# A change to a kernel

A Trainium2 kernel in raw Bass. Each change is traced through the code before it is run; then its result is given, and at the end why.

## The inputs

From the reference program:

~~~python
D_MODEL = 1024
BATCH = 1
SEQ = 512
DEPTH = 1
N_META = 16
BLOCK_Q = 128
EPS = 1e-6
NEG_INF = -1e30
SSM_WIDTH = D_MODEL // 2
SSM_GROUP = 16
SSM_GROUPS = SSM_WIDTH // SSM_GROUP
SSM_STATE = 64
DT_MIN = 1e-3
DT_MAX = 1e-1
ATT_HEADS = 4
QK_DIM = 64
V_DIM = 2 * QK_DIM
ATT_WIDTH = ATT_HEADS * V_DIM
QK_COLS = ATT_HEADS * 2 * QK_DIM
IN_COLS = SSM_WIDTH + 2 * QK_COLS + ATT_WIDTH + 2 * D_MODEL
SPLITS = (SSM_WIDTH,
          SSM_WIDTH + QK_COLS,
          SSM_WIDTH + 2 * QK_COLS,
          SSM_WIDTH + 2 * QK_COLS + ATT_WIDTH,
          SSM_WIDTH + 2 * QK_COLS + ATT_WIDTH + D_MODEL)
D_FF = ((8 * D_MODEL // 3 + 127) // 128) * 128
CONV_W = 3
DEPTH_2 = 2
CHUNK = 64
D_MIX = D_MODEL
GROUP_W = D_MIX // 4
NORM_EPS = 1e-6
MASK_VALUE = -1e30
GATE_FLOOR = 1e-20
A_KERNEL = 31
B_HEADS = 4
B_DK = GROUP_W // B_HEADS
B_DV = GROUP_W // B_HEADS
C_HEADS = 4
C_HEADDIM = GROUP_W // C_HEADS
C_GROUPS = 2
C_STATE = 128
C_CONV = 4
D_HEADS = 4
D_Q_RANK = 256
def setup_inputs(seed=0):
    out = dict(first_inputs(seed))
    for name, value in second_inputs(seed + 1).items():
        if name != "x":
            out[name + "_2"] = value
    return out
def setup_inputs(seed=0):
    import zlib
    import numpy as np
    out = dict(_drawn_inputs(seed))
    spreads = {}
    factors = {'ssm_a_re': 8.0,
     'ssm_a_im': 2.803,
     'ssm_log_dt': 2.808,
     'ssm_b_re': 3.942,
     'ssm_b_im': 3.935,
     'ssm_c_re': 3.981,
     'ssm_c_im': 3.941,
     'ssm_glu_b': 8.0,
     'q_norm_g': 4.218,
     'k_norm_g': 4.335,
     'subln_g': 3.981,
     'conv_b': 6.959,
     'post_norm_g_2': 3.042,
     'a_dw_b_2': 4.817,
     'a_ln_g_2': 8.0,
     'a_ln_b_2': 8.0,
     'a_pw_b_2': 5.95,
     'b_norm_g_2': 6.365,
     'c_norm_g_2': 3.848,
     'd_qa_g_2': 8.0,
     'd_kva_g_2': 8.0}
    for name, (base, spread) in spreads.items():
        noise = np.random.default_rng([zlib.crc32(name.encode()), seed]).standard_normal(out[name].shape)
        drawn = base * np.exp(spread * noise) if base else spread * noise
        out[name] = jnp.asarray(drawn.astype(out[name].dtype))
    for name, factor in factors.items():
        out[name] = (out[name] * factor).astype(out[name].dtype)
    return out
~~~

## The kernel

This version passes the check below. Parts that the changes do not touch are left out, as marked.

~~~python
from contextlib import ExitStack
import numpy as np
import concourse.bass as bass
from concourse import mybir
F32 = mybir.dt.float32
I32 = mybir.dt.int32
ACT = mybir.ActivationFunctionType
ALU = mybir.AluOpType
AX = mybir.AxisListType
P = 128
D = 1024
KD = D // P
NMETA = 16
SEQ = 512
T = SEQ + NMETA
H = T // 2
WSLOTS = 4
EPS = 1e-6
NFF = 22
FF0 = 12 + 4 + 16 + 2 + 8 + 8
# ... lines 21 to 34 left out
VEC2 = [("pre", 8), ("post", 8), ("dww", 2 * (TAPS + 1)), ("dwb", 2), ("lng", 2), ("lnb", 2), ("pwb", 2), ("lbl", 4),
        ("bng", 2), ("ccw", 24), ("ccb", 6), ("dtb", 1), ("alog", 1), ("dsk", 2), ("cng", 2), ("qag", 2), ("kvg", 1), ("isl", 1)]
CONSTS = [("ident", P), ("ones", P), ("pair64", P), ("mult", 28), ("lvl", 256), ("dist", T), ("mlamask", SEQ), ("causal", P),
# ... lines 38 to 47 left out
PHASE1 = ["u0", "u1", "u2", "u3", "q0", "q1", "nq0", "q2", "nq1", "q3", "nq2", "k0", "nq3", "tr0", "tr1", "tr2", "tr3",
# ... lines 49 to 56 left out
SWQ, SWR, SWK, SWV, SWP = 0, 768, 1024, 1280, 1536
WO = 4
UP1 = WO + NFF
def product_order():
    order = [(0, x) for x in (0, 3, 1, 2, 4, 5, 6)] + [(1, x) for x in range(7)]
    order += [(i, x) for i in (2, 3) for x in (0, 1, 2, 5, 6)] + [(2, 3), ("n", 0), (2, 4), (3, 3), (3, 4)]
    order += [(4, 0), (5, 0), ("n", 1), (4, 1), (5, 1)] + [(i, x) for i in (4, 5) for x in (4, 3, 2, 5, 6)]
    return order + [(i, x) for i in range(6, UP1 + 4) for x in range(7)]
def numbered(keys):
# ... lines 66 to 75 stand in the diff
    def __call__(self, name, add=1):
        self.base[name] = self.base.get(name, 0) + add
        return self.now(name)
    def now(self, name):
        return self.sems[name], self.base.get(name, 0)
def build(nc, a, out):
    with ExitStack() as ctx:
        def sb(name, shape, dt=F32):
            return ctx.enter_context(nc.sbuf_tensor(name, shape, dt))
        SEMS = {}
# ... lines 86 to 89 left out
        for b in range(8):
            sem(f"ba{b}")
# ... lines 92 to 100 left out
        for k in range(WSLOTS):
            sem(f"w_ready{k}")
            sem(f"w_free{k}")
        for name in ("par_in", "cst_in", "sc_far", "g_full", "ones_in", "eps_ready", "v_zero", "v_ready", "v_part", "o_turned", "v_fold", "s5_dt", "ys_gelu",
                     "out_done", "dve_step", "act_step", "pool_step", "sq_ready", "rms_root", "hn_ready", "s5_x", "s5_ph",
# ... lines 106 to 113 left out
        ring = sb("ring", [P, WSLOTS, 1024])
        X = sb("X", [P, KD, T])
        HN = sb("HN", [P, KD, T])
        R = sb("R", [P, T])
# ... lines 118 to 122 left out
        def c(name, lo=0, n=None, rows=P):
            s, e = CC[name]
            return cst[0:rows, s + lo:e if n is None else s + lo + n]
# ... lines 126 to 147 left out
        SS = cut(2 * 4 * (NB4 + 1), 2, 4, NB4 + 1)
# ... lines 149 to 151 left out
        COS = sb("COS", [P, SEQ])
        SIN = sb("SIN", [P, SEQ])
# ... lines 154 to 175 left out
        epsc = sb("epsc", [P, 4])
# ... lines 177 to 187 left out
        SA = cut(2 * 4 * 512, 2, 4, 512)
# ... lines 189 to 191 left out
        UU = cut(2 * 257, 2, 257)
# ... lines 193 to 195 left out
        UW = cut(4 * 257, 4, 257)
# ... lines 197 to 201 left out
        KH = NFF // 2
# ... lines 203 to 213 left out
        XK = X[:, :, NMETA:T]
        SW = V[:].rearrange("p a b -> p (a b)")[:, 0:NSW]
        PAR2 = V[:].rearrange("p a b -> p (a b)")[:, NSW:NSW + LAYERS * NV2].rearrange("p (l c) -> p l c", l=LAYERS)
        def v2(l, name, k=0, m=1, rows=P):
            s_ = V2[name][0] + k
            return PAR2[0:rows, l, s_:s_ + m]
# ... lines 220 to 272 left out
        HF = [slice(0, 256), slice(256, 512)]
        def bank(b):
            return PS[b // 2][:, b % 2, :]
# ... lines 276 to 283 left out
        def _(sp):
            n = Tally("sp", sp, SEMS)
            head = 3 * P + 28
            sp.dma_start(cst[:, 0:head], a["cst"][:, 0:head]).then_inc(SEMS["ones_in"], 16)
# ... lines 288 to 291 left out
            def load(k):
                if k >= WSLOTS:
                    sp.wait_ge(*n(f"w_free{k % WSLOTS}"))
                sp.dma_start(ring[:, k % WSLOTS, :], w[k]).then_inc(SEMS[f"w_ready{k % WSLOTS}"], 16)
# ... lines 296 to 300 left out
            sp.dma_start(cst[:, head:], a["cst"][:, head:]).then_inc(SEMS["cst_in"], 16)
# ... lines 302 to 309 left out
            for h, q in enumerate(HF):
                for t in range(KD):
                    sp.wait_ge(SEMS["x2"], (LAYERS - 1) * 2 * KD + h * KD + t + 1)
                    sp.dma_start(out[t][:, q], XK[:, t, q]).then_inc(SEMS["out_done"], 16)
            sp.wait_ge(SEMS["out_done"], 2 * 16 * KD)
        @block.tensor
        def _(pe):
# ... lines 317 to 320 left out
            def put(p, counted=True):
                pe.wait_ge(*n.now(f"free{p}"))
                if counted:
                    n.base[f"free{p}"] = n.base.get(f"free{p}", 0) + 1
            def slot(k):
                pe.wait_ge(*n(f"w_ready{k}", 16))
            def freed(ins, k):
                ins.then_inc(SEMS[f"w_free{k}"], 1)
            def norm_sum():
                put(0, False)
                for k in (0, 1, 2, 3, KD - 1):
                    if k < 4:
                        pe.wait_ge(*n("sq_ready"))
                    else:
                        pe.wait_ge(*n("sq_sum"))
# ... lines 336 to 420 left out
            over = {(0, 1): 3, (4, 1): 0, (4, 2): 1, (KD - 1, 2): 2}
# ... lines 422 to 452 left out
            def gate_half(k, h):
                if h == 0:
                    slot(k % 4)
                pe.wait_ge(*n.now(f"g_free{h}"))
# ... lines 457 to 534 left out
            for h in range(2):
                pe.wait_ge(*n.now(f"g_free{h}"))
# ... lines 537 to 578 left out
            def bank_free(at):
# ... lines 580 to 588 left out
                elif old[1] in (0, 3):
                    pe.wait_ge(SEMS["snap"], KEPT[old])
                else:
                    pe.wait_ge(SEMS["ff_u"], READ[old])
            half = [slice(14 + 257 * h, 271 + 257 * h) for h in range(2)]
            def product(i, x):
                at = AT[i, x]
                k = FF0 + 2 * (i - WO)
                sa, sv, s_ = k % WSLOTS, (k + 1) % WSLOTS, SA[:, i % 2]
                left = (ring[:, sa, 0:512], ring[:, sa, 512:1024], s_[:, 1], s_[:, 0], s_[:, 3], s_[:, 2], ring[:, sv, 512:1024])[x]
                rows = PJ[:, 12:20, :] if i < WO else HN[:, :, :]
                lo, hi = ([rows[:, r:r + 4, q] for q in half] for r in (0, 4))
# ... lines 601 to 610 left out
                over = []
                if at == 0:
                    over = [(FF0 - 2 * WO - 1) % WSLOTS]
                elif ORDER[at - 1][1] == 6:
                    k0 = FF0 + 2 * (ORDER[at - 1][0] - WO)
                    over = [(k0 + 1) % WSLOTS, k0 % WSLOTS]
                bank_free(at)
                for b in range(4):
                    if i == WO and x in (0, 1, 4):
                        pe.wait_ge(SEMS["hn_ready"], hn0 + {0: 1, 1: 5, 4: 9}[x] + b)
                    ins = mm(PS[at % 8 // 2][:, at % 2, 0:257], left[:, b * P:b * P + P], right[:, b, :], start=(b == 0), stop=(b == 3))
                    if over:
                        freed(ins, over.pop(0))
                ins.then_inc(SEMS["ff_p"], 1)
            def half_sum(h):
                at = AT["n", h]
                bank_free(at)
                pe.wait_ge(*n("sq_sum"))
                pe.wait_ge(SEMS["sq_ready"], n.base["sq_ready"] - (4 if h == 0 else 0))
                for k in range(6 - h, KD):
                    ins = mm(PS[at % 8 // 2][:, at % 2, 0:257], c("ones"), HN[:, k, half[h]], start=(k == 6 - h), stop=(k == KD - 1))
# ... lines 632 to 643 left out
            product(3, 4)
            product(4, 0)
            product(5, 0)
            half_sum(1)
            product(4, 1)
            product(5, 1)
            for i in (4, 5):
                for x in (4, 3, 2, 5, 6):
                    product(i, x)
# ... lines 653 to 669 stand in the diff
                            if steps[q][0] != m:
                                continue
                            b, w0 = steps[q][1], q * P
                            left = (ring[:, sa, w0:w0 + P], ring[:, sa, 512 + w0:512 + w0 + P], SA[:, j % 2, 1, w0:w0 + P],
                                    SA[:, j % 2, 0, w0:w0 + P], SA[:, j % 2, 3, w0:w0 + P], SA[:, j % 2, 2, w0:w0 + P],
                                    ring[:, sv, 512 + w0:512 + w0 + P])[x]
                            right = (hid[:, b, 0:256], hid[:, KH + b, 0:256], hid_t(1, b, 1)[:, 0], hid_t(0, b, 1)[:, 0],
                                     hid[:, KH + b, 256:512], hid_t(2, b, 1)[:, 0], hid_t(3, b, 1)[:, 0])[x]
                            at = AT[UP1 + m, x]
                            if b == 0:
                                bank_free(at)
                            ins = mm(PS[at % 8 // 2][:, at % 2, 0:256], left, right, start=(b == 0), stop=(b == KH - 1))
                            if b == KH - 1:
# ... lines 683 to 690 stand in the diff
                    pe.wait_ge(s, uses)
# ... lines 692 to 708 stand in the diff
                        slot(r)
                        take(b)
                    for i in range(lo, hi):
                        if j == 0:
                            chunk_in(i)
                        ins = mm(bank(b), ring[:, r, i * P:i * P + P], HN[:, i, 0:SEQ], start=(i == 0), stop=(i == KD - 1))
                        if i == 0 or (i == 1 and j == 0 and l == 0):
                            freed(ins, (r - 1 - i) % WSLOTS)
                    if hi == KD:
                        ins.then_inc(SEMS[f"ba{b}"], 1)
                def half(i):
                    part(10 + i // 2, 4 * (i % 2), 4 * (i % 2) + 4)
                def d_sums():
                    pe.wait_ge(*n("d_tok"))
                    take(2)
                    for b in range(2):
                        ins = mm(bank(2), c("ones"), SQD[:, b, :], start=(b == 0), stop=(b == 1))
                    ins.then_inc(SEMS["ba2"], 1)
                    take(3)
                    mm(bank(3), c("ones"), SQD[:, 2, :], start=True, stop=True).then_inc(SEMS["ba3"], 1)
                def d_query(h):
                    x = (6, 7, 2, 3)[h]
                    take(x)
# ... lines 732 to 734 left out
                    ins.then_inc(SEMS[f"ba{x}"], 1)
                def d_swapped():
                    take(5)
# ... lines 738 to 740 left out
                def d_keys(g):
                    for x in range(2):
                        take(4 + 2 * g + x)
                    for x in range(2):
                        b, hk = 4 + 2 * g + x, SWK + (2 * g + x) * 64
                        mm(bank(b)[64 * x:64 * x + 64], SW[:, hk:hk + 64], CK, start=True, stop=True).then_inc(SEMS[f"ba{b}"], 1)
                def d_values():
                    for x in range(2):
# ... lines 749 to 752 left out
                        ins.then_inc(SEMS[f"ba{2 + x}"], 1)
# ... lines 754 to 784 left out
                def b_level(i):
# ... lines 786 to 788 left out
                    for x in range(8):
                        cc, t = x // 4, x % 4
                        for hh in range(2):
# ... lines 792 to 795 left out
                            if x == 7:
                                ins.then_inc(SEMS[f"bd{6 + hh}" if i < 4 else f"ba{6 + hh}"], 1)
                def b_values():
                    pe.wait_ge(*n("b_tok"))
                    for x in range(2):
# ... lines 801 to 804 left out
                        ins.then_inc(SEMS[f"ba{6 + x}"], 1)
                def b_keys():
                    pe.wait_ge(*n("b_mul"))
                    for x in range(2):
# ... lines 809 to 812 left out
                        ins.then_inc(SEMS[f"ba{6 + x}"], 1)
# ... lines 814 to 841 left out
                def b_sums():
                    pe.wait_ge(*n("b_tok"))
                    for cc in range(2):
                        take(4 + cc)
                        mm(bank(4 + cc), c("pair64"), SQB[:, cc, :], start=True, stop=True).then_inc(SEMS[f"ba{4 + cc}"], 1)
# ... lines 847 to 866 left out
                def c_decay():
                    pe.wait_ge(*n("c_mul"))
                    for h in range(4):
                        take(2 + h)
                        mm(bank(2 + h), c("sel4", h * P, P, 4), AC4[0:4, :], start=True, stop=True).then_inc(SEMS[f"ba{2 + h}"], 1)
# ... lines 872 to 892 left out
                def c_states():
                    pe.wait_ge(*n("c_mul"))
                    pe.wait_ge(*n("c_tok"))
                    for x in range(2):
                        take(2 + x)
# ... lines 898 to 902 left out
                def c_out():
                    pe.wait_ge(*n("c_mul", 2))
                    pe.wait_ge(*n("c_cme"))
                    take(6)
                    take(7)
                    for e in range(2):
                        pair = [(g, 2 * g + (g + e) % 2, slice(64 * ((g + e) % 2), 64 * ((g + e) % 2) + 64)) for g in range(2)]
                        for t in range(4):
                            ts_ = slice(t * P, t * P + P)
                            for g, h, rows in pair:
                                ins = mm(bank(6 + g)[rows, ts_], XDT[:, t, h, :], DD[:, h, ts_], start=True, stop=(t == 0))
                            if t == 0:
                                continue
                            for g, h, rows in pair:
                                ins = mm(bank(6 + g)[rows, ts_], HS[:, t - 1, h * 64:h * 64 + 64], EAB[:, h, ts_], start=False, stop=True)
                                if t == 3 and e:
                                    ins.then_inc(SEMS[f"bd{6 + g}"], 1)
                def c_sums():
                    pe.wait_ge(*n("c_tok"))
# ... lines 922 to 933 stand in the diff
                pe.wait_ge(*n("small_in", 16))
                pe.wait_ge(*n("d_mul"))
                d_swapped()
                d_query(0)
                d_query(1)
                part(6)
                d_query(2)
                d_query(3)
                part(7)
# ... lines 943 to 945 left out
                part(8)
                part(9)
                pe.wait_ge(*n("d_tok"))
                pe.wait_ge(*n("d_q"))
                s, uses = n.now("bf4")
# ... lines 951 to 1028 left out
                for i in range(4):
                    j = NPROJ + i
                    slot(j % WSLOTS)
                    take(j % 2)
                    for x, src in enumerate((24, 25, 26, 27, 20, 21, 22, 23)):
# ... lines 1034 to 1036 left out
                        ins = mm(bank(j % 2), ring[:, j % WSLOTS, b * P:b * P + P], PJ2[:, src, :], start=(x == 0), stop=(x == KD - 1))
                        if x == 0:
                            freed(ins, (j - 1) % WSLOTS)
                    ins.then_inc(SEMS[f"ba{j % 2}"], 1)
                def tail(i, h, lo=0, hi=KD):
                    j = NPROJ + i
                    if lo == 0:
                        if h == 0:
                            slot(j % WSLOTS)
                        take(j % 2)
                    for x, src in enumerate((24, 25, 26, 27, 20, 21, 22, 23)):
                        if not lo <= x < hi:
                            continue
                        b = src - 20
# ... lines 1051 to 1069 stand in the diff
                def post_sum(h):
                    take(2)
                    pe.wait_ge(*n("y_sum"))
                    mm(bank(2)[:, 0:256], c("ones"), PJ2[:, KD - 2, HF[h]], start=True, stop=False)
                    pe.wait_ge(*n("y_sq", KD if h == 0 else 4))
                    mm(bank(2)[:, 0:256], c("ones"), PJ2[:, KD - 1, HF[h]], start=False, stop=True).then_inc(SEMS["ba2"], 1)
                def pre_sum(h):
                    take(3)
                    for k in range(KD):
                        pe.wait_ge(*n("sq_ready"))
                        ins = mm(bank(3)[:, 0:256], c("ones"), HN[:, k, HF[h]], start=(k == 0), stop=(k == KD - 1))
                    ins.then_inc(SEMS["ba3"], 1)
# ... lines 1082 to 1091 left out
                if l + 1 < LAYERS:
                    head(0, 0, 0, 4)
                    post_sum(1)
                    head(0, 0, 4, KD)
                    head(1, 0)
                    head(2, 0)
                    pre_sum(1)
                    head(3, 0)
# ... lines 1100 to 1102 left out
        def _(act):
            n = Tally("act", act, SEMS)
            af = nc.scalar.activation
            def step(ins):
                ins.then_inc(SEMS["act_step"], 1)
                act.wait_ge(*n("act_step"))
            def mark(name):
                act.drain().then_inc(SEMS[name], 1)
            act.wait_ge(SEMS["eps_ready"], 1)
            def log_exp():
                nc.scalar.preload_act_table_set("natural_log_exp_and_others")
            def norm(src, ready, nb=2, width=H):
                log_exp()
                for k in range(KD):
                    ready(k)
                    af(HN[:, k, 0:nb * width], src[:, k, :], ACT.Square).then_inc(SEMS["sq_ready"], 1)
                root(nb, width)
            def root(nb=2, width=H):
                act.wait_ge(*n("act_full0"))
                step(af(R[:, 0:nb * width].rearrange("p (a b) -> p a b", a=nb), PS[0][:, 0:nb, 0:width], ACT.Ln,
                        bias=epsc[:, 0:1], scale=1.0 / D))
                af(R[:, 0:nb * width], R[:, 0:nb * width], ACT.Exp, scale=-0.5).then_inc(SEMS["rms_root"], 1)
            log_exp()
            act.wait_ge(SEMS["par_in"], 16)
            af(s5c[:, 0, :], par1[:, V1["ldt"][0]:V1["ldt"][1]], ACT.Exp).then_inc(SEMS["s5_dt"], 1)
            for k in range(KD):
                act.wait_ge(SEMS[f"x_in{k}"], 16)
                af(HN[:, k, :], X[:, k, :], ACT.Square).then_inc(SEMS["sq_ready"], 1)
# ... lines 1131 to 1136 left out
            step(act.drain())
# ... lines 1138 to 1145 left out
            def square(dst):
                step(act.drain())
                af(R[:, :], PJ[:, dst, :], ACT.Square).then_inc(SEMS["qk_sq"], 1)
            def sqroot(name, j):
                p = BANK[name]
                act.wait_ge(*n(f"act_full{p}"))
                af(two(RT[:, j, :]), halves(p), ACT.Ln, bias=epsc[:, 0:1], scale=1.0 / 64).then_inc(SEMS[f"free{p}"], 1)
                step(act.drain())
                af(RT[:, j, :], RT[:, j, :], ACT.Exp, scale=-0.5).then_inc(SEMS["qk_root"], 1)
# ... lines 1155 to 1165 left out
            step(act.drain())
# ... lines 1167 to 1235 left out
            for k in range(2):
                act.wait_ge(*n(f"act_full{k}"))
                af(two(PJ[:, 12 + k, :]), halves(k), ACT.Tanh, scale=0.5).then_inc(SEMS[f"free{k}"], 1)
            act.wait_ge(*n("qk_n"))
            step(act.drain())
            af(PJ[:, 0:4, :], PJ[:, 0:4, :], ACT.Gelu_apprx_tanh).then_inc(SEMS["ys_gelu"], 1)
            def gate(k, h):
                act.wait_ge(*n("g_full"))
                af(PJ[:, 12 + k, h * H:h * H + H], PS[h][:, 1, 0:H], ACT.Tanh, scale=0.5).then_inc(SEMS[f"g_free{h}"], 1)
# ... lines 1245 to 1258 left out
            def weighed(h, t):
# ... lines 1260 to 1263 left out
                af(OR[0:rows, h * 5 + t, :], PS[1][0:rows, 0, 0:P], ACT.Copy, scale=rs).then_inc(SEMS["free1"], 1)
# ... lines 1265 to 1298 left out
            step(act.drain())
            step(af(st[:, OS:OS + 5 * HEADS], st[:, OS:OS + 5 * HEADS], ACT.Ln, bias=epsc[:, 0:1], scale=1.0 / P))
            af(st[:, OS:OS + 5 * HEADS], st[:, OS:OS + 5 * HEADS], ACT.Exp, scale=-0.5).then_inc(SEMS["o_root"], 1)
            gate(15, 1)
            for m in range(4):
                act.wait_ge(*n(f"act_full{m}"))
                af(two(TH[:, m, :]), halves(m), ACT.Tanh, scale=0.5, bias=glub2[:, m:m + 1]).then_inc(SEMS["glu_th"], 1)
            for h in range(HEADS):
                act.wait_ge(*n(f"act_full{h}"))
                af(PJ[:, h + 4, 0:NMETA], ps(h)[:, 0:NMETA], ACT.Copy, scale=lamc[:, 6:7])
                af(PJ[:, h + 4, NMETA:T], ps(h)[:, P:P + SEQ], ACT.Copy, scale=lamc[:, 6:7]).then_inc(SEMS[f"free{h}"], 1)
# ... lines 1310 to 1312 left out
            def square(k, q):
                act.wait_ge(*n("h_ready"))
                af(HN[:, k, q], X[:, k, q], ACT.Square).then_inc(SEMS["sq_ready"], 1)
            def half_rms(h):
                b, q = AT["n", h] % 8, half[h]
                act.wait_ge(*n("act_full0"))
                af(R[:, q], PS[b // 2][:, b % 2, 0:257], ACT.Ln, bias=epsc[:, 0:1], scale=1.0 / D).then_inc(SEMS["n_read"], 1)
                step(act.drain())
                af(R[:, q], R[:, q], ACT.Exp, scale=-0.5).then_inc(SEMS["rms_root"], 1)
# ... lines 1322 to 1324 left out
            def kept(i, x):
                at = AT[i, x]
                act.wait_ge(SEMS["ff_p"], DONE[i, x])
                af(SN[:, i % 2, x // 3], PS[at % 8 // 2][:, at % 2, 0:257], ACT.Copy, scale=0.5 if i < WO else 1.0)\
                    .then_inc(SEMS["snap"], 1)
# ... lines 1330 to 1340 left out
            kept(3, 0)
# ... lines 1342 to 1344 left out
            kept(2, 3)
# ... lines 1346 to 1348 left out
            kept(3, 3)
            square(7, half[1])
            square(6, half[1])
            kept(4, 0)
            kept(5, 0)
            half_rms(1)
            nc.scalar.preload_act_table_set("gelu_apprx_tanh_and_others")
            kept(4, 3)
            gelu()
            kept(5, 3)
            for i in range(6, UP1):
                kept(i, 0)
                gelu()
                kept(i, 3)
            gelu()
            act.wait_ge(*n("d_trig_arg"))
            af(COS[:, :], COS[:, :], ACT.Sin)
            af(SIN[:, :], SIN[:, :], ACT.Sin).then_inc(SEMS["d_trig"], 1)
            kept(UP1, 0)
            kept(UP1, 3)
            def full(b):
                act.wait_ge(*n(f"ba{b}"))
# ... lines 1371 to 1389 stand in the diff
                def head(j, q, w=256):
                    full(j % 2)
                    o = bank(j % 2)[:, 0:w]
                    if j < 3:
                        af(SQD[:, j, q], o, ACT.Square)
                        released(af(PJ2[:, (18, 19, 17)[j], q], o, ACT.Copy), j % 2)
                    else:
                        af(PJ2[:, 16, q], o, ACT.Copy)
                        released(af(KRR[rr, q], o[96:128], ACT.Copy), 1)
                def evac_gate(j, dst, x):
                    full(j % 2)
                    af(GT[x // 2][:, x % 2, :], bank(j % 2), ACT.Tanh, scale=0.5)
                    released(af(PJ2[:, dst, :], bank(j % 2), ACT.Copy), j % 2)
                def swapped():
                    full(5)
                    for h in range(HEADS):
                        ins = af(QR[rr, h, :], bank(5)[32 * h:32 * h + 32], ACT.Copy, scale=-(QKR ** -0.5))
                    released(ins, 5)
                def query(h):
                    x = (6, 7, 2, 3)[h]
                    full(x)
                    released(af(QF[0:QKR, h, :], bank(x)[0:QKR], ACT.Copy, scale=-(QKR ** -0.5)), x)
                    mark("d_qe")
                def d_exps(t):
                    act.wait_ge(*n("d_sc"))
                    x = SD[:, t, 0:t * P + P]
                    af(x, x, ACT.Exp, bias=sd[:, t:t + 1], scale=-1.0, accum_out=sd[:, 4 + t:5 + t])
# ... lines 1417 to 1421 left out
                def b_rect(i):
                    m = 1 << i
                    act.wait_ge(SEMS["b_zero"], 1)
                    full(6)
                    full(7)
                    for b in range(P // (2 * m)):
                        r0 = 2 * m * b
                        ins = af(BS[r0:r0 + m, :, :, r0 + m:r0 + 2 * m],
                                 PS[3][r0:r0 + m].rearrange("p h (x q) -> p h x q", x=8)[:, :, :, m * b:m * b + m], ACT.Copy)
                    released(ins, 6)
                    mark("bf7")
                    mark("b_act")
# ... lines 1434 to 1444 stand in the diff
                full(2)
                released(af(RD[:, 0, :], bank(2), ACT.Ln, bias=epsc[:, 0:1], scale=1.0 / 256), 2)
                full(3)
                released(af(RD[:, 1, :], bank(3), ACT.Ln, bias=epsc[:, 0:1], scale=1.0 / P), 3)
                step(act.drain())
                af(RD[:, :, :], RD[:, :, :], ACT.Exp, scale=-0.5).then_inc(SEMS["d_root"], 1)
                evac(4, 6)
                evac(5, 8, ACT.Tanh)
                mark("a_act")
                act.wait_ge(*n("c_dve"))
                step(af(R[0:4, 0:SEQ], R[0:4, 0:SEQ], ACT.Exp, scale=-1.0))
                af(LB2[0:4, 0:1], v2(l, "alog", rows=4), ACT.Exp)
                af(R[0:4, 0:SEQ], R[0:4, 0:SEQ], ACT.Ln, bias=epsc[0:4, 2:3]).then_inc(SEMS["c_act"], 1)
# ... lines 1458 to 1461 left out
                af(LB[:, 4:6], LB[:, 4:6], ACT.Tanh, scale=0.5).then_inc(SEMS["b_act"], 1)
# ... lines 1463 to 1467 left out
                for g in range(2):
                    for x in range(2):
                        b = 4 + 2 * g + x
                        full(b)
                        released(af(KF[0:64, 2 * g + x, :], bank(b)[64 * x:64 * x + 64], ACT.Copy), b)
                for x in range(2):
                    full(2 + x)
                    released(af(VD[:, 2 * x:2 * x + 2, :].rearrange("p a b -> p (a b)"), bank(2 + x), ACT.Copy), 2 + x)
# ... lines 1476 to 1481 left out
                for h in range(HEADS):
# ... lines 1483 to 1493 left out
                    if h == 2:
                        act.wait_ge(*n("a_dve"))
                        af(SQA[:, :, :], CA[:, :, :], ACT.Square).then_inc(SEMS["a_sq"], 1)
# ... lines 1497 to 1509 left out
                    if h == 2:
# ... lines 1511 to 1513 left out
                        step(act.drain())
                        af(RA, RA, ACT.Exp, scale=-0.5).then_inc(SEMS["a_act"], 1)
# ... lines 1516 to 1536 left out
                    if h == 2:
                        c_tanh(1)
                        act.wait_ge(*n("a_dve"))
                        af(SQA[:, :, :], CA[:, :, :], ACT.Tanh, scale=0.5).then_inc(SEMS["a_act"], 1)
# ... lines 1541 to 1563 left out
                af(WCOL[:, :, :], WCOL[:, :, :], ACT.Exp).then_inc(SEMS["c_act"], 1)
# ... lines 1565 to 1567 left out
                af(DD[:, :, :], DD[:, :, :], ACT.Exp).then_inc(SEMS["c_act"], 1)
                act.wait_ge(*n("b_dve"))
                af(SQB[:, :, :], ACC[:, :, :], ACT.Square).then_inc(SEMS["b_tok"], 1)
# ... lines 1571 to 1576 left out
                step(act.drain())
                af(RB[:, :, :], RB[:, :, :], ACT.Exp, scale=-0.5).then_inc(SEMS["b_act"], 1)
# ... lines 1579 to 1584 left out
                af(SQC[:, :, :], YC[:, :, :], ACT.Square).then_inc(SEMS["c_tok"], 1)
# ... lines 1586 to 1588 left out
                step(act.drain())
                af(RC[:, :, :], RC[:, :, :], ACT.Exp, scale=-0.5).then_inc(SEMS["c_act"], 1)
# ... lines 1591 to 1593 left out
                def evac_y(i, q, w=256):
                    full(i % 2)
                    af(PJ2[:, i, q], bank(i % 2)[:, 0:w], ACT.Square).then_inc(SEMS["y_sq"], 1)
                    released(af(HNY[:, i, q], bank(i % 2)[:, 0:w], ACT.Copy), i % 2)
                def half_root(b, q):
                    full(b)
                    released(af(R[:, q], bank(b)[:, 0:256], ACT.Ln, bias=epsc[:, 0:1], scale=1.0 / D), b)
                    step(act.drain())
                    af(R[:, q], R[:, q], ACT.Exp, scale=-0.5).then_inc(SEMS["rms_root"], 1)
                def squares(k0, q):
                    for k in range(k0, k0 + 4):
                        act.wait_ge(*n("x2"))
                        af(HN[:, k, q], XK[:, k, q], ACT.Square).then_inc(SEMS["sq_ready"], 1)
# ... lines 1607 to 1632 left out
        def _(pool):
            n = Tally("pool", pool, SEMS)
            tt = nc.gpsimd.tensor_tensor
            def step(ins):
                ins.then_inc(SEMS["pool_step"], 1)
                pool.wait_ge(*n("pool_step"))
# ... lines 1639 to 1670 left out
            for l in range(LAYERS):
                if l == 0:
                    pool.wait_ge(SEMS["o_norm"], 1)
                    pool.dma_start(PAR2[:, :, :], a["par2"]).then_inc(SEMS["par2_in"], 16)
# ... lines 1675 to 1698 left out
        def _(dve):
# ... lines 1700 to 1702 left out
            def link(ins):
                ins.then_inc(SEMS["dve_step"], 1)
                dve.wait_ge(*n("dve_step"))
            def mark(name):
                dve.drain().then_inc(SEMS[name], 1)
            def post(name):
                dve.sem_inc(SEMS[name], 1)
            def join():
                link(dve.drain())
# ... lines 1712 to 1717 left out
            def norm(x, gain, width, t0=0):
                dve.wait_ge(*n("rms_root"))
                for k in range(KD):
                    stt(HN[:, k, 0:width], x[:, k, :], gain(k), R[:, 0:width], ALU.mult, ALU.mult).then_inc(SEMS["hn_ready"], 1)
# ... lines 1722 to 1753 left out
            for k in range(5, KD):
                dve.wait_ge(SEMS["sq_ready"], k + 1)
# ... lines 1756 to 1760 left out
            sa, ca, ka = SIN[:, 0:448], COS[:, 0:448], T2[:, 0, 0:448]
# ... lines 1762 to 1820 left out
            for a_ in range(4):
# ... lines 1822 to 1825 left out
                s0, s1 = (SS[:, r, :, 1:NB4 + 1] for r in range(2))
# ... lines 1827 to 1908 left out
            def sums(i):
                k = FF0 + 2 * (i - WO)
                sa, sv = k % WSLOTS, (k + 1) % WSLOTS
                for k_ in (k, k + 1):
                    dve.wait_ge(SEMS[f"w_ready{k_ % WSLOTS}"], 16 * (k_ // WSLOTS + 1))
                a11, a12 = ring[:, sa, 0:512], ring[:, sa, 512:1024]
                a21, a22 = ring[:, sv, 0:512], ring[:, sv, 512:1024]
                s1, s2, s3, s4 = (SA[:, i % 2, x] for x in range(4))
# ... lines 1917 to 1949 left out
            def part(i, x, w=257):
                at = AT[i, x]
                dve.wait_ge(SEMS["ff_p"], DONE[i, x])
                return PS[at % 8 // 2][:, at % 2, 0:w]
            def kept(i, x, w=257):
                dve.wait_ge(SEMS["snap"], KEPT[i, x])
                return SN[:, i % 2, x // 3, 0:w]
            def kept_sums(i):
                return UW[:, 2 * (i % 2)], UW[:, 2 * (i % 2) + 1]
            def out_first(i):
                x0, (u2, _) = X[:, 2 * i, half[0]], kept_sums(i)
                s1 = kept(i, 0)
                link(tt(x0, x0, s1, ALU.add))
                stt(x0, part(i, 1), 0.5, x0, ALU.mult, ALU.add).then_inc(SEMS["ff_u"], 1)
                if i > 1:
                    mark("h_ready")
                stt(u2, part(i, 2), 0.5, s1, ALU.mult, ALU.add).then_inc(SEMS["ff_u"], 1)
                join()
            def out_over(i):
# ... lines 1969 to 1971 left out
                stt(x0, part(i, 4), 0.5, x0, ALU.mult, ALU.add).then_inc(SEMS["ff_u"], 1)
                mark("h_ready")
            def out_lower(i):
                x1, (u2, u3) = X[:, 2 * i + 1, half[0]], kept_sums(i)
                stt(u3, part(i, 5), 0.5, u2, ALU.mult, ALU.add).then_inc(SEMS["ff_u"], 1)
                join()
                link(tt(x1, x1, u3, ALU.add))
                stt(x1, part(i, 6), 0.5, x1, ALU.mult, ALU.add).then_inc(SEMS["ff_u"], 1)
# ... lines 1980 to 1986 left out
            def squares_added(k, q, value):
                dve.wait_ge(SEMS["sq_ready"], KD + value)
                link(tt(HN[:, k, q], HN[:, k, q], HN[:, k - 1, q], ALU.add))
            def half_norm2(h, k0):
                for k in range(k0, k0 + 4):
                    stt(HN[:, k, half[h]], X[:, k, half[h]], v1("g2", k), R[:, half[h]], ALU.mult, ALU.mult)\
                        .then_inc(SEMS["hn_ready"], 1)
# ... lines 1994 to 2019 left out
            dve.wait_ge(*n("rms_root"))
# ... lines 2021 to 2028 left out
            dve.wait_ge(*n("rms_root"))
# ... lines 2030 to 2047 left out
            lo, hi = quarters(HN[:, :, :])
# ... lines 2049 to 2052 left out
            for j in range(NFF):
# ... lines 2054 to 2056 left out
                s1, u2, u3 = kept(i, 0), UU[:, 0], UU[:, 1]
                tt(FA[:, 0:257], s1, part(i, 1), ALU.add).then_inc(SEMS["ff_u"], 1)
                tt(u2, s1, part(i, 2), ALU.add).then_inc(SEMS["ff_u"], 1)
                join()
                s5 = kept(i, 3)
                link(tt(u3, u2, s5, ALU.add))
                tt(FA[:, 257:514], u3, part(i, 4), ALU.add).then_inc(SEMS["ff_u"], 1)
# ... lines 2064 to 2070 left out
                tt(u3, u2, part(i, 5), ALU.add).then_inc(SEMS["ff_u"], 1)
                join()
                link(tt(BV[:, 255:512], u3, s5, ALU.add))
                tt(BV[:, 0:255], u3[:, 2:257], part(i, 6)[:, 2:257], ALU.add).then_inc(SEMS["ff_u"], 1)
# ... lines 2075 to 2095 left out
            post("d_trig_arg")
            dve.wait_ge(*n("d_trig"))
            link(ts(SIN[:, :], SIN[:, :], c("sgn"), None, ALU.mult))
            def total(m):
                i = UP1 + m
                u2, u3 = UU[:, 0, 0:256], UU[:, 1, 0:256]
                x0, x1 = X[:, 2 * m, NMETA:T], X[:, 2 * m + 1, NMETA:T]
                s1 = kept(i, 0, 256)
                link(tt(x0[:, 0:256], x0[:, 0:256], s1, ALU.add))
                tt(x0[:, 0:256], x0[:, 0:256], part(i, 1, 256), ALU.add).then_inc(SEMS["ff_u"], 1)
                tt(u2, s1, part(i, 2, 256), ALU.add).then_inc(SEMS["ff_u"], 1)
                join()
                s5 = kept(i, 3, 256)
                link(tt(u3, u2, s5, ALU.add))
                link(tt(x0[:, 256:512], x0[:, 256:512], u3, ALU.add))
                tt(x0[:, 256:512], x0[:, 256:512], part(i, 4, 256), ALU.add).then_inc(SEMS["ff_u"], 1)
                mark("x1_ready")
                tt(u3, u2, part(i, 5, 256), ALU.add).then_inc(SEMS["ff_u"], 1)
                link(tt(x1[:, 256:512], x1[:, 256:512], s5, ALU.add))
                tt(x1[:, 0:256], x1[:, 0:256], u3, ALU.add)
                link(tt(x1[:, 256:512], x1[:, 256:512], u3, ALU.add))
                tt(x1[:, 0:256], x1[:, 0:256], part(i, 6, 256), ALU.add).then_inc(SEMS["ff_u"], 1)
# ... lines 2118 to 2142 stand in the diff
                ts(CWH[:, 24:30], v2(l, "ccb", 0, 6), 0.5, None, ALU.mult)
                v.memset(HP[:, :, 0:30], 0.0)
                dve.wait_ge(*n("d_misc"))
                link(ts(DT4, PJ2[0:4, 16, :], v2(l, "dtb", rows=4), None, ALU.add))
                stt(R[0:4, 0:SEQ], DT4, -1.0, DT4, ALU.mult, ALU.max).then_inc(SEMS["c_dve"], 1)
                dve.wait_ge(*n("d_root"))
                for b in range(2):
                    stt(CQ[:, b, :], CQ[:, b, :], v2(l, "qag", b), RD[:, 0, :], ALU.mult, ALU.mult)
                stt(CK, CK, v2(l, "kvg"), RD[:, 1, :], ALU.mult, ALU.mult).then_inc(SEMS["d_mul"], 1)
                dve.wait_ge(*n("c_act"))
                link(stt(DT4, DT4, 0.0, R[0:4, 0:SEQ], ALU.max, ALU.add))
# ... lines 2154 to 2156 left out
                def taps(cc, lo, hi):
                    for tap in range(lo, hi):
                        x, w1 = HP[:, cc, tap:tap + SEQ], DWH[:, 32 * cc + tap:32 * cc + tap + 1]
                        if tap == 0:
                            link(ts(CA[:, cc, :], x, w1, v2(l, "dwb", cc), ALU.mult, ALU.add))
# ... lines 2162 to 2166 left out
                def scores(t):
                    w_ = t * P + P
                    got(2 + t % 2)
                    released(v.tensor_tensor_reduce(SD[:, t, 0:w_], bank(2 + t % 2)[:, 0:w_], c("mlamask", SEQ - w_, w_), 1.0, 3.0e38,
# ... lines 2171 to 2279 left out
                def xs(m):
# ... lines 2281 to 2450 left out
                def residual(q):
                    dve.wait_ge(*n("rms_root"))
                    for k in range(KD):
                        link(stt(PJ2[:, 8 + k, q], HNY[:, k, q], v2(l, "post", k), R[:, q], ALU.mult, ALU.mult))
                        tt(XK[:, k, q], XK[:, k, q], PJ2[:, 8 + k, q], ALU.add).then_inc(SEMS["x2"], 1)
                def half_norm(q):
                    dve.wait_ge(*n("rms_root"))
                    for k in range(KD):
                        stt(HN[:, k, q], XK[:, k, q], v2(l + 1, "pre", k), R[:, q], ALU.mult, ALU.mult).then_inc(SEMS["hn_ready"], 1)
# ... lines 2460 to 2486 left out
def layout(x):
# ... lines 2488 to 2502 left out
    down = f["w_down"][0].reshape(2, NFF // 2, P, 4, 2, P).transpose(3, 1, 4, 2, 0, 5).reshape(NFF // 2, 4, 2, P, 2, P)
# ... lines 2504 to 2601 left out
~~~

## The check

Each version is built for the chip and then run in the instruction-level simulator with its race detector on. The run must end, and the outputs must be finite and agree with the reference within bounds. A version can fail by a data race, a semaphore race, a deadlock, NaN or inf, wrong values, a read of memory that it has not written, or a refusal by the build. The simulator fills memory that was never written with NaN and refuses most reads of bytes that still belong to an earlier tile.

## Change 1, to the kernel above

~~~diff
--- before.py
+++ after.py
@@ -66,10 +66,11 @@
     return {key: k + 1 for k, key in enumerate(keys)}
 ORDER = product_order()
 AT = {key: k for k, key in enumerate(ORDER)}
-DONE = numbered(key for key in ORDER if key[0] != "n")
+LAST = UP1 + 3
+DONE = numbered([key for key in ORDER if key[0] not in ("n", LAST)] + [(LAST, x) for x in (0, 1, 2, 5, 6, 3, 4)])
 KEPT = numbered(key for key in ORDER if key[0] != "n" and key[1] in (0, 3))
 READ = numbered([(i, x) for i in (0, 1) for x in (1, 2, 4, 5, 6)] + [(i, x) for i in (2, 3) for x in (1, 2, 5, 6)]
-                + [(2, 4), (3, 4)] + [(i, x) for i in range(4, UP1 + 4) for x in (1, 2, 4, 5, 6)])
+                + [(2, 4), (3, 4)] + [(i, x) for i in range(4, LAST) for x in (1, 2, 4, 5, 6)] + [(LAST, x) for x in (1, 2, 5, 6, 4)])
 class Tally:
     def __init__(self, who, eng, sems):
         self.who, self.eng, self.sems, self.base = who, eng, sems, {}
@@ -653,17 +654,20 @@
             for i in range(6, UP1):
                 for x in range(7):
                     product(i, x)
-            for g in range(KH):
+            def down(g, xs):
                 j = NFF + g
                 sa, sv = (FF0 + 2 * j) % WSLOTS, (FF0 + 2 * j + 1) % WSLOTS
-                slot(sa)
-                slot(sv)
+                if xs[0] == 0:
+                    slot(sa)
+                    slot(sv)
                 if g < 3:
                     pe.wait_ge(*n("dt_ready"))
                 steps = [divmod(4 * g + q, KH) for q in range(4)]
-                over = [(sa - 1) % WSLOTS, (sa - 2) % WSLOTS]
+                over = [(sa - 1) % WSLOTS, (sa - 2) % WSLOTS] if xs[0] == 0 else []
+                if xs == (3,) and g == KH - 2:
+                    over = [(FF0 + 2 * (NFF + KH) - 1 - y) % WSLOTS for y in range(2)]
                 for m in sorted({m for m, _ in steps}):
-                    for x in range(7):
+                    for x in xs:
                         if x == 2 and m == steps[0][0]:
                             pe.wait_ge(*n("sa_ready"))
                         for q in range(4):
@@ -683,8 +687,10 @@
                                 ins.then_inc(SEMS["ff_p"], 1)
                             elif over:
                                 freed(ins, over.pop(0))
-            pe.wait_ge(SEMS["ff_u"], len(READ))
-            pe.wait_ge(SEMS["snap"], len(KEPT))
+            for g in range(KH - 2):
+                down(g, tuple(range(7)))
+            for g in (KH - 2, KH - 1):
+                down(g, (0, 1, 2, 5, 6))
             def take(b):
                 s, uses = n.now(f"bf{b}")
                 if uses:
@@ -692,17 +698,6 @@
                 n(f"bf{b}")
             turned = [0]
             for l in range(LAYERS):
-                if l == 0:
-                    take(0)
-                    for k in range(5, KD):
-                        if k == 5:
-                            pe.wait_ge(*n("sq_sum"))
-                            n("sq_ready", 6)
-                        else:
-                            pe.wait_ge(*n("sq_ready"))
-                        ins = mm(bank(0), c("ones"), HN[:, k, 0:SEQ], start=(k == 5), stop=(k == KD - 1))
-                    ins.then_inc(SEMS["ba0"], 1)
-                    n("hn_ready", KD)
                 def part(j, lo=0, hi=KD):
                     r, b = j % WSLOTS, j % 2
                     if lo == 0:
@@ -922,12 +917,43 @@
                     for g in range(2):
                         take(4 + g)
                         mm(bank(4 + g), c("ones"), SQC[:, g, :], start=True, stop=True).then_inc(SEMS[f"ba{4 + g}"], 1)
+                def head(j, h, lo=0, hi=KD):
+                    if lo == 0:
+                        if h == 0:
+                            slot(j)
+                        take(j % 2)
+                    for x in range(lo, hi):
+                        if j == 0:
+                            pe.wait_ge(*n("hn_ready"))
+                        ins = mm(bank(j % 2)[:, 0:256], ring[:, j, x * P:x * P + P], HN[:, x, HF[h]], start=(x == 0), stop=(x == KD - 1))
+                        if x == 0 and (j == 0) == (h == 0):
+                            freed(ins, (j - 1) % WSLOTS)
+                    if hi == KD:
+                        ins.then_inc(SEMS[f"ba{j % 2}"], 1)
+                def first_sum(h):
+                    take(3)
+                    pe.wait_ge(*n("sq_sum") if h == 0 else n.now("sq_sum"))
+                    for k in range(5, KD):
+                        if k > 5:
+                            pe.wait_ge(SEMS["sq_ready"], n.base["sq_ready"] + 8 + 2 * h)
+                        ins = mm(bank(3)[:, 0:256], c("ones"), HN[:, k, HF[h]], start=(k == 5), stop=(k == KD - 1))
+                    ins.then_inc(SEMS["ba3"], 1)
                 if l == 0:
-                    for j in range(4):
-                        part(j)
-                else:
-                    for j in range(4):
-                        head(j, 1)
+                    for g in (KH - 2, KH - 1):
+                        down(g, (3,))
+                    pe.wait_ge(SEMS["ff_u"], READ[LAST, 6])
+                    first_sum(0)
+                    for g in (KH - 2, KH - 1):
+                        down(g, (4,))
+                    pe.wait_ge(SEMS["snap"], len(KEPT))
+                    head(0, 0)
+                    first_sum(1)
+                    n("sq_ready", 10)
+                    pe.wait_ge(SEMS["ff_u"], len(READ))
+                    for j in (1, 2, 3):
+                        head(j, 0)
+                for j in range(4):
+                    head(j, 1)
                 d_sums()
                 part(4)
                 part(5)
@@ -1051,19 +1077,6 @@
                         ins = mm(bank(j % 2)[:, 0:256], ring[:, j % WSLOTS, b * P:b * P + P], PJ2[:, src, HF[h]],
                                  start=(x == 0), stop=(x == KD - 1))
                         if x == 0 and (i == 4) == (h == 0):
-                            freed(ins, (j - 1) % WSLOTS)
-                    if hi == KD:
-                        ins.then_inc(SEMS[f"ba{j % 2}"], 1)
-                def head(j, h, lo=0, hi=KD):
-                    if lo == 0:
-                        if h == 0:
-                            slot(j)
-                        take(j % 2)
-                    for x in range(lo, hi):
-                        if j == 0:
-                            pe.wait_ge(*n("hn_ready"))
-                        ins = mm(bank(j % 2)[:, 0:256], ring[:, j, x * P:x * P + P], HN[:, x, HF[h]], start=(x == 0), stop=(x == KD - 1))
-                        if x == 0 and (j == 0) == (h == 0):
                             freed(ins, (j - 1) % WSLOTS)
                     if hi == KD:
                         ins.then_inc(SEMS[f"ba{j % 2}"], 1)
@@ -1371,19 +1384,6 @@
             def released(ins, b):
                 ins.then_inc(SEMS[f"bf{b}"], 1)
             for l in range(LAYERS):
-                if l == 0:
-                    log_exp()
-                    for k in range(KD):
-                        if k % 2 == 0 and k:
-                            kept(UP1 + k // 2, 0)
-                            kept(UP1 + k // 2, 3)
-                        act.wait_ge(SEMS["x1_ready"], k + 1)
-                        af(HN[:, k, 0:SEQ], XK[:, k, :], ACT.Square).then_inc(SEMS["sq_ready"], 1)
-                    full(0)
-                    ins = af(R[:, 0:SEQ], bank(0), ACT.Ln, bias=epsc[:, 0:1], scale=1.0 / D)
-                    released(ins, 0)
-                    step(act.drain())
-                    af(R[:, 0:SEQ], R[:, 0:SEQ], ACT.Exp, scale=-0.5).then_inc(SEMS["rms_root"], 1)
                 def evac(j, dst, func=ACT.Copy):
                     full(j % 2)
                     released(af(PJ2[:, dst, :], bank(j % 2), func, scale=1.0 if func == ACT.Copy else 0.5), j % 2)
@@ -1434,11 +1434,34 @@
                 def c_tanh(m):
                     act.wait_ge(*n("c_dve"))
                     af(PJ2[:, 10 + m, :], CX[:, m % 3, :], ACT.Tanh).then_inc(SEMS["c_th"], 1)
+                def first_square(k, q):
+                    act.wait_ge(*n("x1_ready"))
+                    af(HN[:, k, q], XK[:, k, q], ACT.Square).then_inc(SEMS["sq_ready"], 1)
+                def first_root(q):
+                    full(3)
+                    released(af(R[:, q], bank(3)[:, 0:256], ACT.Ln, bias=epsc[:, 0:1], scale=1.0 / D), 3)
+                    step(act.drain())
+                    af(R[:, q], R[:, q], ACT.Exp, scale=-0.5).then_inc(SEMS["rms_root"], 1)
+                if l == 0:
+                    log_exp()
+                    for k in range(6):
+                        if k % 2 == 0 and k:
+                            kept(UP1 + k // 2, 0)
+                            kept(UP1 + k // 2, 3)
+                        first_square(k, slice(0, SEQ))
+                    kept(LAST, 0)
+                    first_square(6, HF[0])
+                    first_square(7, HF[0])
+                    kept(LAST, 3)
+                    first_root(HF[0])
+                    first_square(7, HF[1])
+                    first_square(6, HF[1])
+                    head(0, HF[0])
+                    first_root(HF[1])
+                    for j in (1, 2, 3):
+                        head(j, HF[0])
                 for j in range(4):
-                    if l == 0:
-                        head(j, slice(0, SEQ), SEQ)
-                    else:
-                        head(j, HF[1])
+                    head(j, HF[1])
                     if j == 2:
                         mark("d_tok")
                 mark("d_misc")
@@ -2118,25 +2141,48 @@
                 mark("x1_ready")
             n.base["sq_ready"] = KD + 12
             sums(UP1 + 2)
-            for m in range(4):
+            for m in range(3):
                 total(m)
                 for g in range(3 * m + 3, min(3 * m + 6, KH)):
                     sums(UP1 + g)
-                if m == 3:
-                    break
                 for k in range(2 * m, 2 * m + 2):
                     dve.wait_ge(*n("sq_ready"))
                     if k:
                         link(tt(HN[:, k, 0:SEQ], HN[:, k, 0:SEQ], HN[:, k - 1, 0:SEQ], ALU.add))
             post("sq_sum")
+            def first_norm(q):
+                dve.wait_ge(*n("rms_root"))
+                for k in range(KD):
+                    stt(HN[:, k, q], XK[:, k, q], v2(0, "pre", k), R[:, q], ALU.mult, ALU.mult).then_inc(SEMS["hn_ready"], 1)
+            u2, u3, u4 = UU[:, 0, 0:256], UU[:, 1, 0:256], UW[:, 0, 0:256]
+            x0, x1 = XK[:, 6, :], XK[:, 7, :]
+            s1 = kept(LAST, 0, 256)
+            link(tt(x0[:, HF[0]], x0[:, HF[0]], s1, ALU.add))
+            tt(x0[:, HF[0]], x0[:, HF[0]], part(LAST, 1, 256), ALU.add).then_inc(SEMS["ff_u"], 1)
+            mark("x1_ready")
+            tt(u2, s1, part(LAST, 2, 256), ALU.add).then_inc(SEMS["ff_u"], 1)
+            join()
+            tt(u3, u2, part(LAST, 5, 256), ALU.add).then_inc(SEMS["ff_u"], 1)
+            join()
+            link(tt(x1[:, HF[0]], x1[:, HF[0]], u3, ALU.add))
+            tt(x1[:, HF[0]], x1[:, HF[0]], part(LAST, 6, 256), ALU.add).then_inc(SEMS["ff_u"], 1)
+            mark("x1_ready")
+            s5 = kept(LAST, 3, 256)
+            tt(u4, u2, s5, ALU.add)
+            link(tt(u3, u3, s5, ALU.add))
+            link(tt(x1[:, HF[1]], x1[:, HF[1]], u3, ALU.add))
+            post("x1_ready")
+            link(tt(x0[:, HF[1]], x0[:, HF[1]], u4, ALU.add))
+            dve.wait_ge(SEMS["par2_in"], 16)
+            first_norm(HF[0])
+            tt(x0[:, HF[1]], x0[:, HF[1]], part(LAST, 4, 256), ALU.add).then_inc(SEMS["ff_u"], 1)
+            mark("x1_ready")
+            first_norm(HF[1])
             def got(b):
                 dve.wait_ge(*n(f"bd{b}"))
             def released(ins, b):
                 ins.then_inc(SEMS[f"bf{b}"], 1)
-            dve.wait_ge(SEMS["par2_in"], 16)
             for l in range(LAYERS):
-                if l == 0:
-                    norm(XK, lambda k: v2(l, "pre", k), SEQ)
                 tt(LB[:, 4:6], v2(l, "lbl", 2, 2), v2(l, "lbl", 0, 2), ALU.subtract).then_inc(SEMS["b_dve"], 1)
                 ts(DWH[:, :], v2(l, "dww", 0, 64), 0.5, None, ALU.mult)
                 ts(CWH[:, 0:24], v2(l, "ccw", 0, 24), 0.5, None, ALU.mult)
~~~

### Trace

1. Hunks in order.
   - Tables: LAST = UP1 + 3; `DONE` and `READ` get a new order for LAST (`ff_p`, `ff_u`).
   - TensorE: the down loop becomes `down(g, xs)`. For the last two g the products 3 and 4 are deferred, and the frees of ring slots change (`w_free*`).
   - TensorE: the two waits on `ff_u` and `snap` and the whole-width layer 0 sum in bank 0 go. `head` moves up, `first_sum` in bank 3 is new, and `part(0..3)` becomes `head(j, 0)` and `head(j, 1)` for l = 0.
   - ScalarE: the whole-width squares and root become `first_square` and `first_root`, with half evacuations through `head`.
   - VectorE: `total(3)` is written out in halves with `u4` in UW, and `first_norm` replaces the layer 0 `norm`.

2. Numbers. FF0 = 12+4+16+2+8+8 = 50, UP1 = 26, LAST = 29, KH = 11. ORDER holds 14+10+5+5+10 = 44 entries before i = 6, and 24·7 = 168 after, so 212. LAST sits at 205..211, which gives x0..x6 banks 5, 6, 7, 0, 1, 2, 3.

3. Does `down` finish products in the order of `DONE`? The steps of g = 8 are (2,10), (3,0), (3,1), (3,2); g = 9 has (3,3..6); g = 10 has (3,7..10). At g = 8 all seven x run, so (28, x) finishes 0..6 in order and all of LAST's banks are opened there with `bank_free`. Pass (0,1,2,5,6) of g = 10 ends those five, then `(3,)`, then `(4,)`. That is exactly 0,1,2,5,6,3,4. No disagreement.

4. Is `READ` met in order? VectorE reads `part(LAST, 1)`, 2, 5, 6, then 4 after `first_norm(HF[0])`. The table says (1, 2, 5, 6, 4). Bank 3 held x6; PE waits `READ[LAST, 6]` before `first_sum(0)`. Bank 0 held x3; `pe.wait_ge(SEMS["snap"], len(KEPT))` stands before `head(0, 0)`. Bank 1 held x4; the wait for `len(READ)` stands before `head(1, 0)`. All three reuses are ordered.

5. Arithmetic of the last total: x0 low gets s1 + p1; u2 = s1 + p2; u3 = u2 + p5; x1 low gets u3 + p6; u4 = u2 + s5; x1 high gets u3 + s5; x0 high gets u4 + p4. The old `total` gives the same sums. `u4` is written before a linked instruction on the same in-order engine and read only later. What else shares the bytes of UW is left out.

6. Counts of `x1_ready`: six marks from m = 0..2, then x0 low, x1 low, x1 high, x0 high, ten in all. ScalarE takes six whole squares, then (6, low), (7, low), (7, high), (6, high). The ninth is `post` after a `link`, so x1 high has landed. `sq_ready`: `first_sum(0)` asks base + 8 = 6 + 2, `first_sum(1)` asks base + 10. `n("sq_ready", 10)` then settles the tally.

7. Can the halves wait on each other? ScalarE: `first_root(HF[0])` needs bank 3, which PE fills after products 3 and ff_u 6, both available by then. VectorE's `first_norm(HF[0])` needs that root and feeds `head(0, 0)`. Product 4 was issued before it, and x0 high follows the norm, giving `first_square(6, HF[1])`. ScalarE's `head(0, HF[0])` needs only `ba0`. No cycle appears. HN's low half is rewritten only after `first_sum(0)` completed; `first_sum(1)` reads the high half.

8. Ring slots in `down`: sa = (94 + 2g) % 4. g = 9 uses slots 0, 1 (weights 112, 113), g = 10 uses slots 2, 3 (114, 115). First pass of g = 9 frees 3, 2; of g = 10 frees 1, 0. Do the deferred products still need the ring? x3 reads `SA[:, j % 2, 0...]` and x4 reads `SA[:, j % 2, 3...]`; the ring is not touched. The `sa_ready` wait at x == 2 precedes each free of the pair. No early overwrite from this.

9. Who frees 114 and 115? For `xs == (3,)`, g = 9: `over = [(FF0 + 2 * (NFF + KH) - 1 - y) % WSLOTS for y in range(2)]` = 115 % 4, 114 % 4 = 3, 2. The four matmuls have b = 3..6, none is KH - 1, so `elif over` frees slot 3, then slot 2. Both are released once here.

10. Then `head(0, 0)`: `if x == 0 and (j == 0) == (h == 0): freed(ins, (j - 1) % WSLOTS)`. With j = 0, h = 0 the test is true, and (0 - 1) % 4 = 3. Slot 3 is freed a second time. The old code freed 3 and 2 once each, in `part(0)` at i = 0 and i = 1. Is some other free of slot 3 now missing to make up for it? `head(1,0)`, `head(2,0)`, `head(3,0)`, `head(0,1)` free none; `head(1,1)` frees 0, `head(2,1)` frees 1, `head(3,1)` frees 2, and `part(4)` frees 3 for weight 119. Each of 116..119 has its own free, so `w_free3` is one too high from `head(0, 0)` on.

11. Effect on the loads. `load(k)` does `sp.wait_ge(*n(f"w_free{k % WSLOTS}"))`, one count per load. Load 119 takes the free from step 9. Load 123, into slot 3, should wait for `part(4)` but is already satisfied by the surplus. Load 122 waits for slot 2, freed by the first matmul of `head(3, 1)`. So 123 may start as soon as x = 0 of `head(3, 1)` completes, while x = 1..7 still read `ring[:, 3, x * P:...]`. Nothing orders the DMA write with those reads. Whether lines 296–309 put another wait among the loads is not shown; `load` itself has no other wait.

12. The surplus persists: load 127 takes the free by `part(4)`, while `part(7)` reads weight 123 in slot 3 and its first matmul frees slot 2 for load 126. The same overlap returns every round. All increments of `w_free3` come from PE in order, so the wait itself is not ambiguous; the fault is in memory.

13. Forecast: counts, banks and the split arithmetic hold, but slot 3 of the ring is freed twice, and a weight DMA overwrites it while TensorE still reads it. The race detector should report this before any output is compared; wrong values would be the later consequence.

Verdict before the run: it fails with a data race (chance of passing: 4 in 100).

### Result

The version failed with a data race.

~~~text
RaceCondition: Single-core race (core 0)
WRITE(ring) without proper synchronization with prior op READ(ring) which is PE instruction #2112, but this WRITE is only synchronized with PE instructions through #2111. The current op is SDMA packets on HWDGE queue of SP (qSPDynamicHW) engines 0,1,2,3,4,5,6,7,8,9,10,11,12,13,14,15 (#144 on engine 0).
Prior Instruction I-3288 :  PE Matmult out=[dt.float32@PS0_set+512:[[1024, 128], [1, 256]]] in=[dt.float32@HN_set+784:[[4224, 128], [1, 256]], dt.float32@ring_set+3200:[[4096, 128], [1, 128]]] start_tensor_calc=False stop_tensor_calc=False tile_size=(128, 128) tile_position=(0, 0) 
Current Instruction I-317 :  SP DMACopy wait:S[w_free3]>=31 out=[dt.float32@ring_set+3072:[[4096, 128], [1, 1024]]] in=[dt.float32@wst_set+16121856:[[1024, 128], [1, 1024]]] queue=qSPDynamicHW mode=Copy oob_is_err=True cce_op=AluOpType.bypass single_packet=False ant_dge_precooked=True  update:S[w_ready3]+=16
~~~

## Trying a fix

Steps 9 to 11 found this. The read, `ring_set+3200` with `HN_set+784` into `PS0_set+512`, is x = 1 of `head(3, 1)`; the write at `ring_set+3072` loads weight 16121856 / 131072 = 123. Its wait is 31, where step 11's arithmetic gives 30, so a left-out line likely adds one count. One release of slot 3 must go.

~~~diff
--- before.py
+++ after.py
@@ -666,5 +666,5 @@
                 over = [(sa - 1) % WSLOTS, (sa - 2) % WSLOTS] if xs[0] == 0 else []
                 if xs == (3,) and g == KH - 2:
-                    over = [(FF0 + 2 * (NFF + KH) - 1 - y) % WSLOTS for y in range(2)]
+                    over = [(FF0 + 2 * (NFF + KH) - 2) % WSLOTS]
                 for m in sorted({m for m, _ in steps}):
                     for x in xs:
~~~

The deferred pass now frees only slot 2, and `head(0, 0)` frees slot 3 once, as `part(0)` did. A test on `l` in `head` would also hit the call `head(0, 0, 0, 4)` at the end of layer 0, which needs its free. Weight 119 waits for `head(0, 0)`, which needs only slot 0, so no cycle appears. The remaining risk is a second fault: two extra `sq_ready` counts in left-out lines, or the wait in `sums` before SA is rewritten. Chance of passing: 70 in 100.

The patched version passed the check.

The run confirms that one surplus free of slot 3 was the fault, and finds nothing behind it; the patched version was not run on a chip. The patch cures it. It gives up the early free of slot 3: load 119 now waits for `head(0, 0)`. "needs only slot 0" is false: that call also waits for `hn_ready`, and the wait on `snap` that guards bank 0 stands before it. None of these waits needs weight 119. The count added by a left-out line stays a guess.

## Why change 1 failed

The deciding rule is the code's: one free per load, issued after the slot's last reader. In the kernel before the change `part(0)` was the only place freeing slots 3 and 2 at this point, once each, which kept the counts level. A chip is exposed too: the Trainium skill says engines are ordered only through semaphores, so the DMA may overwrite weights still being read. Not run on a chip.

The trace in hindsight. Step 10 decided it, with step 9, and step 11 named the exact pair that the message shows; these steps hold. Step 11 left lines 296–309 open; the report settles that no wait there orders this load. Step 5 left the sharing of UW open, and steps 3 to 7 closed the new order and counts; the patched version keeps all of that and passes, in the simulator. Step 12's repetition in later rounds was not seen, since the check stopped at the first race.

To carry over. When a change moves a helper that frees ring slots to a new first caller, list every free per slot between two loads: one surplus count stays in the semaphore and lets a later load start while the slot is still being read.
